# A change to a kernel

A Trainium2 kernel in Tile. Each change is traced through the code before it is run; then its result is given, and at the end why.

## The inputs

From the reference program:

~~~python
D_MODEL = 2048
BATCH = 1
SEQ = 256
DEPTH = 1
HEAD_DIM = 128
N_HEADS_A = 8
D_A = N_HEADS_A * HEAD_DIM
DILATION_PATTERNS = ((128, 1), (512, 4), (2048, 16))
N_BUCKETS = 32
MAX_DISTANCE = 2048
CHUNK = 128
N_GROUPS_B = 8
D_GROUP_B = 128
D_B = N_GROUPS_B * D_GROUP_B
D_FF = 4 * D_MODEL
D_IN = 3 * D_A + 2 * D_B + 2 * D_MODEL
SPLITS = tuple(np.cumsum([D_A, D_A, D_A, D_B, D_B, D_MODEL]).tolist())
ALPHA = (2 * DEPTH) ** 0.25
BETA = (8 * DEPTH) ** -0.25
LN_EPS = 1e-5
NEG_INF = -1e30
kernel_name = "hybrid_dilated_attn_gmlp_block"
_first_inputs = setup_inputs
_narrow_inputs = setup_inputs
~~~

The reference program's inputs, by name, type and shape:

~~~text
x: float32 [1, 256, 2048]
w_in: float32 [1, 2048, 9216]
rel_bias: float32 [32, 8]
ln_v_gain: float32 [1, 1024]
ln_v_bias: float32 [1, 1024]
w_spatial: float32 [1, 8, 128, 128]
b_spatial: float32 [1, 8, 128]
w_proj_a: float32 [1, 1024, 2048]
w_proj_b: float32 [1, 1024, 2048]
w_out: float32 [1, 2048, 2048]
ln1_gain: float32 [1, 2048]
ln1_bias: float32 [1, 2048]
w_ff1: float32 [1, 2048, 8192]
b_ff1: float32 [1, 8192]
w_ff2: float32 [1, 8192, 2048]
b_ff2: float32 [1, 2048]
ln2_gain: float32 [1, 2048]
ln2_bias: float32 [1, 2048]
~~~

## The kernel

This version passes the check below.

~~~python
import math
from contextlib import ExitStack
import numpy as np
import concourse.bass as bass
import concourse.tile as tile
from concourse import mybir
from concourse.masks import make_identity
from concourse._compat import with_exitstack
F32 = mybir.dt.float32
F32R = mybir.dt.float32r
I32 = mybir.dt.int32
AF = mybir.ActivationFunctionType
ALU = mybir.AluOpType
AX = mybir.AxisListType
P = 128
S = 256
NT = S // P
D = 2048
H = 8
DH = 128
DA = H * DH
G = 8
DB = G * 128
FF = 4 * D
CW = 512
KC = 4
KH = 2
NRAW = 3
RING = tuple(f"R{i}" for i in range(6))
LOOK = len(RING) - 1
NCT = CW // P
WARM = (256, 256, 256, 128)
EARLY = 3
NBUCKET = 32
MAXDIST = 2048
ALPHA = 2.0 ** 0.25
EPS = 1e-5
NEG = -1e30
SCALE = DH ** -0.5
PATTERNS = ((128, 1), (512, 4), (2048, 16))
MAGIC = 0x5F3759DF
def shape_constants():
    m = np.arange(384)
    n = 255 - m
    nf = np.maximum(n, 1).astype(np.float32)
    ex = NBUCKET // 2
    large = ex + (np.log(nf / np.float32(ex)) / np.float32(math.log(MAXDIST / ex))
                  * np.float32(NBUCKET - ex)).astype(np.int32)
    bucket = np.where(n < ex, np.maximum(n, 0), np.minimum(large, NBUCKET - 1))
    def count(k):
        return sum(((k >= 0) & (k % d == 0) & (k <= w)).astype(np.float32) for w, d in PATTERNS)
    oh = np.zeros((P, 384), np.float32)
    oh[bucket, 383 - m] = 1.0
    oh[NBUCKET, 383 - m] = np.where(count(n) > 0, 0.0, NEG)
    mult = count(128 + np.arange(P)[:, None] - np.arange(256)[None, :])
    return oh, mult.astype(np.float32)
@with_exitstack
def block_kernel(ctx: ExitStack, tc: tile.TileContext, xT, x, w_in, rel_bias, lnv_g, lnv_b, wsT, b_sp,
                 w_pa, w_pb, w_out, ln1_g, ln1_b, ln1_gT, ln1_bT, w_ff1, b_ff1, w_ff2, b_ff2, ln2_g, ln2_b,
                 c_oh, c_mult, out):
    nc = tc.nc
    big = ctx.enter_context(tc.tile_pool(name="big", bufs=1))
    raws = ctx.enter_context(tc.tile_pool(name="raws", bufs=NRAW))
    work = ctx.enter_context(tc.tile_pool(name="work", bufs=2))
    small = ctx.enter_context(tc.tile_pool(name="small", bufs=2))
    dram = ctx.enter_context(tc.tile_pool(name="dram", bufs=1, space=bass.MemoryType.DRAM))
    ps = ctx.enter_context(tc.tile_pool(name="ps", bufs=6, space=bass.MemoryType.PSUM))
    psx = ctx.enter_context(tc.tile_pool(name="psx", bufs=2, space=bass.MemoryType.PSUM))
    ctx.enter_context(tc.manual_schedule())
    def f32(ap):
        return ap.bitcast(F32)
    def bcast(src, n, off=0):
        return bass.AP(tensor=src.tensor, offset=src.offset + off, ap=[[0, P], [1, n]])
    def hilo(hi, lo, src):
        nc.scalar.activation(hi, src, AF.Copy)
        nc.vector.tensor_tensor(lo, src, f32(hi), op=ALU.subtract)
    chunks, pieces, steps = [], [], []
    raw_t, load_with, split_with, load_post = {}, {}, {}, {}
    free = []
    state = dict(split=0)
    class Group:
        def __init__(self, src, col, nk, act, mode, evac, row=0, tags=(), early=None, after=None):
            self.src, self.col, self.nk, self.act, self.mode, self.evac = src, col, nk, act, mode, evac
            self.row, self.tags, self.early, self.after = row, tags, early, after
            self.p = {}
    def add_pieces(g, sizes=None, cs=None):
        out = []
        for c in cs or range(g.nk // KC):
            r0 = g.row + c * KC * P
            chunks.append(g.src[r0:r0 + KC * P, g.col:g.col + CW].rearrange("(k p) n -> p k n", p=P))
            k0 = 0
            for n in (sizes or {}).get(c, (KH,) * (KC // KH)):
                out.append(len(pieces))
                pieces.append(dict(g=g, chunk=len(chunks) - 1, k0=k0, k=c * KC + k0, n=n, last=k0 + n == KC, uses=0))
                k0 += n
        return out
    def add_step(piece, part, first=False, last=False):
        pieces[piece]["uses"] += 1
        steps.append((piece, part, first, last))
        return len(steps) - 1
    def add_group(g, sizes=None):
        hs = add_pieces(g, sizes)
        for h in hs:
            add_step(h, "all", h == hs[0], h == hs[-1])
    def issue_load(j):
        if j >= len(chunks):
            return
        raw_t[j] = raws.tile([P, KC, CW], F32, name="raw")
        parts = [(h["k0"], h["n"]) for h in pieces if h["chunk"] == j] if j < 4 else [(0, KC)]
        for k0, n in parts:
            nc.sync.dma_start(raw_t[j][:, k0:k0 + n, :], chunks[j][:, k0:k0 + n, :])
            if j in load_with:
                load_with[j](k0, n)
    lows = []
    def emit_low(h):
        sl = raw_t[h["chunk"]][:, h["k0"]:h["k0"] + h["n"], :]
        nc.vector.tensor_tensor(h["lo"], sl, f32(h["hi"]), op=ALU.subtract)
        if h["last"]:
            issue_load(h["chunk"] + NRAW)
            for f in load_post.pop(h["chunk"], []):
                f()
    def emit_lows(n):
        for _ in range(n):
            emit_low(lows.pop(0))
    def emit_splits():
        while state["split"] < len(pieces):
            h = pieces[state["split"]]
            early = h["g"].early
            if lows and early is None:
                return
            tags = h["g"].tags
            tag = next((t for t in free if t in tags), None) or next((t for t in free if t in RING), None)
            if tag is None:
                return
            free.remove(tag)
            if h["chunk"] in split_with:
                split_with[h["chunk"]](h["k0"], h["n"])
            n = h["n"]
            t = big.tile([P, 2, KH, CW], F32R, name="w2", tag=tag)
            h["tag"], h["hi"], h["lo"] = tag, t[:, 0, :n, :], t[:, 1, :n, :]
            sl = raw_t[h["chunk"]][:, h["k0"]:h["k0"] + n, :]
            nc.scalar.activation(h["hi"], sl, AF.Copy)
            state["split"] += 1
            if early is not None and h["k"] >= early * KH:
                lows.append(h)
            else:
                emit_low(h)
    def bank(g, i):
        if i not in g.p:
            g.p[i] = ps.tile([P, CW], F32, name="mm")
        return g.p[i]
    def run_step(s):
        piece, part, first, last = steps[s]
        h = pieces[piece]
        g, n, k0 = h["g"], h["n"], h["k"]
        hi, lo = h["hi"], h["lo"]
        if g.mode == "as":
            toks = range(NT) if part == "all" else [part]
            if n == 1:
                ps_ = [bank(g, i) for i in toks]
                av = g.act(k0)
                a = [[av[:, e * S + i * P:e * S + (i + 1) * P] for e in range(2)] for i in toks]
                for i in toks:
                    nc.tensor.matmul(ps_[i], a[i][0], hi[:, 0], start=first, stop=False)
                    nc.tensor.matmul(ps_[i], a[i][1], hi[:, 0], start=False, stop=False)
                for i in toks:
                    nc.tensor.matmul(ps_[i], a[i][0], lo[:, 0], start=False, stop=False)
            for i in toks if n > 1 else ():
                t, cs = (i[0], slice(i[1] * S, (i[1] + 1) * S)) if isinstance(i, tuple) else (i, slice(0, CW))
                p = bank(g, i)[:, cs]
                for kk in range(n):
                    av = g.act(k0 + kk)
                    ah, al = av[:, t * P:(t + 1) * P], av[:, S + t * P:S + (t + 1) * P]
                    nc.tensor.matmul(p, ah, hi[:, kk, cs], start=first and kk == 0, stop=False)
                    nc.tensor.matmul(p, ah, lo[:, kk, cs], start=False, stop=False)
                    nc.tensor.matmul(p, al, hi[:, kk, cs], start=False, stop=last and kk == n - 1)
        else:
            toks = {"lo01": (0, 1), "lo23": (2, 3)}.get(part, range(NCT))
            for ot in toks:
                p = bank(g, ot)
                ws_ = slice(ot * P, (ot + 1) * P)
                for kk in range(n):
                    av = g.act(k0 + kk)
                    st, en = first and kk == 0, last and kk == n - 1
                    if part == "all":
                        nc.tensor.matmul(p, hi[:, kk, ws_], av, start=st, stop=False)
                    if part in ("all", "lo01", "lo23"):
                        nc.tensor.matmul(p[:, :S], lo[:, kk, ws_], av[:, :S], start=False, stop=en)
                    if part in (0, 1):
                        ts = slice(part * P, (part + 1) * P)
                        nc.tensor.matmul(p.rearrange("p (a t) -> p a t", a=2)[:, :, ts], hi[:, kk, ws_],
                                         av.rearrange("p (a t) -> p a t", a=2)[:, :, ts], start=st, stop=False)
        h["uses"] -= 1
        if h["uses"] == 0:
            free.append(h["tag"])
        if last:
            for i in toks:
                g.evac(i, g.p.pop(i))
            if g.after and not g.p:
                g.after()
    later, rounds = [], []
    def halves(p, bias=None):
        t = work.tile([P, S], F32, name="half", tag="half", bufs=3)
        if bias is None:
            nc.scalar.activation(t, p[:, S:], AF.Copy)
        else:
            nc.scalar.activation(t, p[:, S:], AF.Identity, bias=bias)
        s = work.tile([P, S], F32, name="sum", tag="sum", bufs=7)
        nc.vector.tensor_tensor(s, p[:, :S], t, op=ALU.add)
        return s
    def quads(name, tags):
        return [big.tile([P, 4, 2 * S], F32R, name=f"{name}{i}", tag=t) for i, t in enumerate(tags)]
    xs = quads("xs", [f"S1{i}" for i in range(4)])
    qT = big.tile([P, H, S], F32, name="qT", tag="A0")
    kT = big.tile([P, H, S], F32, name="kT", tag="A1")
    vN = big.tile([P, NT, DA], F32, name="vN", tag="A2")
    Bt = big.tile([P, H, S], F32, name="Bt", tag="A3")
    attnT = quads("attnT", ["A4", "A5"])
    vb = big.tile([P, NT, DB], F32, name="vb", tag="S5")
    lnv = big.tile([P, 2, DB], F32, name="lnv", tag="S6")
    wb = big.tile([P, 2, G, P], F32, name="wb", tag="W")
    ws, bsp = wb[:, 0], wb[:, 1]
    mult = big.tile([P, S], F32, name="mult")
    ident = big.tile([P, P], F32, name="ident")
    bff1 = big.tile([P, FF // P], F32, name="bff1")
    gb1 = big.tile([P, 2, D // P], F32, name="gb1")
    c15 = big.tile([P, 1], F32, name="c15")
    tiles = {}
    def bias_rows():
        rb = work.tile([P, P], F32, name="rb", tag="pt")
        oh = work.tile([P, 384], F32, name="oh", tag="e")
        nc.gpsimd.memset(rb, 0.0)
        nc.gpsimd.memset(rb[NBUCKET:NBUCKET + 1, :H], 1.0)
        nc.sync.dma_start(rb[:NBUCKET, :H], rel_bias)
        nc.sync.dma_start(oh, c_oh)
        tiles["rb"], tiles["oh"] = rb, oh
    def bias_toeplitz():
        pr = psx.tile([P, CW], F32, name="aux")
        nc.tensor.matmul(pr[:, :384], tiles["rb"], tiles["oh"], start=True, stop=True)
        rows = work.tile([H, 384], F32, name="rows", tag="s")
        nc.scalar.activation(rows, pr[:H, :384], AF.Copy)
        scr = dram.tile([H, 384], F32, name="scr")
        nc.gpsimd.dma_start(scr, rows)
        base = scr[:, :]
        nc.gpsimd.dma_start(Bt, bass.AP(tensor=base.tensor, offset=base.offset + 1,
                                        ap=[[1, P], [384, H], [1, S]]))
    att = {}
    def attn_scores(h):
        p = psx.tile([P, CW], F32, name="aux")
        nc.tensor.matmul(p[:, :P], qT[:, h, :P], kT[:, h, :P], start=True, stop=True)
        nc.tensor.matmul(p[:, P:P + S], qT[:, h, P:], kT[:, h, :], start=True, stop=True)
        s = work.tile([P, P + S], F32, name="s", tag="s")
        ng = small.tile([P, NT], F32, name="ng")
        den = small.tile([P, NT], F32, name="den")
        for t, (sl, bt) in enumerate(((slice(0, P), Bt[:, h, P - 1::-1]), (slice(P, P + S), Bt[:, h, ::-1]))):
            nc.vector.scalar_tensor_tensor(s[:, sl], p[:, sl], SCALE, bt, op0=ALU.mult, op1=ALU.add)
            nc.vector.tensor_reduce(ng[:, t:t + 1], s[:, sl], axis=AX.X, op=ALU.max, negate=True)
        e = work.tile([P, P + S], F32, name="e", tag="e")
        for t, (sl, mu) in enumerate(((slice(0, P), mult[:, P:]), (slice(P, P + S), mult))):
            nc.scalar.activation(e[:, sl], s[:, sl], AF.Exp, bias=ng[:, t:t + 1])
            nc.vector.scalar_tensor_tensor(s[:, sl], e[:, sl], 1.0, mu, op0=ALU.mult, op1=ALU.mult,
                                           accum_out=den[:, t:t + 1])
        rec = small.tile([P, NT], F32, name="rec")
        nc.vector.reciprocal(rec, den)
        for t, sl in enumerate((slice(0, P), slice(P, P + S))):
            nc.vector.tensor_scalar(e[:, sl], s[:, sl], rec[:, t:t + 1], None, op0=ALU.mult)
        att[h] = e
    def attn_transpose(h):
        e = att[h]
        p = psx.tile([P, CW], F32, name="aux")
        for c in range(3):
            nc.tensor.transpose(p[:, c * P:(c + 1) * P], e[:, c * P:(c + 1) * P], ident)
        pt = work.tile([P, P + S], F32, name="pt", tag="pt")
        nc.scalar.activation(pt, p[:, :P + S], AF.Copy)
        att[h] = pt
    def attn_values(h):
        pt = att.pop(h)
        p = psx.tile([P, CW], F32, name="aux")
        nc.tensor.matmul(p[:, :S], vN[:, 0, h * DH:(h + 1) * DH], pt[:, :S], start=True, stop=False)
        nc.tensor.matmul(p[:, P:S], vN[:, 1, h * DH:(h + 1) * DH], pt[:, S:], start=False, stop=True)
        d = attnT[h // 4][:, h % 4, :]
        hilo(d[:, :S], d[:, S:], p[:, :S])
    def rsqrt(var, n):
        v = small.tile([P, n], F32, name="rv")
        hv = small.tile([P, n], F32, name="rh")
        y = small.tile([P, n], F32, name="ry")
        t = small.tile([P, n], F32, name="rt")
        nc.vector.tensor_scalar(v, var, EPS, None, op0=ALU.add)
        nc.vector.tensor_scalar(hv, var, EPS, -0.5, op0=ALU.add, op1=ALU.mult)
        nc.vector.tensor_scalar(y.bitcast(I32), v.bitcast(I32), -0.5, float(MAGIC), op0=ALU.mult, op1=ALU.add)
        for _ in range(3):
            if n == 1:
                nc.vector.scalar_tensor_tensor(t, y, hv, y, op0=ALU.mult, op1=ALU.mult)
            else:
                nc.vector.tensor_tensor(t, y, y, op=ALU.mult)
                nc.vector.tensor_tensor(t, t, hv, op=ALU.mult)
            nc.vector.scalar_tensor_tensor(y, t, 1.5, y, op0=ALU.add, op1=ALU.mult)
        return y
    def rsqrt_act(var):
        v, hv, y, t = (small.tile([P, 1], F32, name=n) for n in ("rv", "rh", "ry", "rt"))
        nc.vector.tensor_scalar(v, var, EPS, None, op0=ALU.add)
        nc.vector.tensor_scalar(hv, var, EPS, -0.5, op0=ALU.add, op1=ALU.mult)
        nc.vector.tensor_scalar(y.bitcast(I32), v.bitcast(I32), -0.5, float(MAGIC), op0=ALU.mult, op1=ALU.add)
        for _ in range(3):
            nc.scalar.activation(t, y, AF.Copy, scale=hv)
            nc.scalar.activation(t, t, AF.Identity, scale=y, bias=c15)
            nc.scalar.activation(y, y, AF.Copy, scale=t)
        return y
    def ln_stats(t):
        mv = small.tile([P, 2], F32, name="mv", bufs=4)
        nc.vector.bn_aggr(mv, tiles["st"][:, t, :, :].rearrange("p a b -> p (a b)"))
        tiles["mv", t], tiles["r", t] = mv, rsqrt(mv[:, 1:2], 1)
    def ln_v_stats():
        st = tiles["vst"]
        mv = small.tile([P, NT, 2], F32, name="mvv")
        for t in range(NT):
            nc.vector.bn_aggr(mv[:, t, :], st[:, t, :, :].rearrange("p a b -> p (a b)"))
        tiles["vmv"], tiles["vr"] = mv, rsqrt(mv[:, :, 1], NT)
    def ln_v(t, c):
        mv, r = tiles["vmv"], tiles["vr"]
        sl = slice(c * CW, (c + 1) * CW)
        nc.vector.scalar_tensor_tensor(vb[:, t, sl], vb[:, t, sl], mv[:, t, 0:1], lnv[:, 0, sl],
                                       op0=ALU.subtract, op1=ALU.mult)
        nc.vector.scalar_tensor_tensor(vb[:, t, sl], vb[:, t, sl], r[:, t:t + 1], lnv[:, 1, sl],
                                       op0=ALU.mult, op1=ALU.add)
    def gmlp(g):
        uT = tiles["uT"]
        if g == 0:
            tiles["gmlpT"] = quads("gmlpT", ["S40", "S41"])
        p = psx.tile([P, CW], F32, name="aux")
        for c in range(NT):
            nc.tensor.matmul(p[:, c * P:(c + 1) * P], vb[:, c, g * P:(g + 1) * P], ws[:, g, :],
                             start=True, stop=True)
        z = work.tile([P, NT, P], F32, name="z", tag="half", bufs=3)
        nc.vector.tensor_tensor(z, p[:, :S].rearrange("p (c i) -> p c i", c=NT),
                                bsp[:, g:g + 1, :].to_broadcast([P, NT, P]), op=ALU.add)
        zz = work.tile([P, S], F32, name="zz", tag="sum", bufs=7)
        nc.vector.tensor_tensor(zz, z.rearrange("p c i -> p (c i)"), uT[:, g, :], op=ALU.mult)
        d = tiles["gmlpT"][g // 4][:, g % 4, :]
        rounds.append((hilo, d[:, :S], d[:, S:], zz))
    def ev_qk(dst, base):
        def ev(ot, p):
            t = work.tile([P, S], F32, name="half", tag="half", bufs=3)
            nc.scalar.activation(t, p[:, S:], AF.Copy)
            nc.vector.tensor_tensor(dst[:, base + ot, :], p[:, :S], t, op=ALU.add)
        return ev
    def ev_v(base):
        def ev(ot, p):
            nc.scalar.activation(vN[:, ot, base:base + CW], p, AF.Copy)
        return ev
    def ev_vb(c):
        def ev(ot, p):
            if c == 0 and ot == 0:
                tiles["vst"] = small.tile([P, NT, 2, 6], F32, name="vst", bufs=1)
            d = vb[:, ot, c * CW:(c + 1) * CW]
            nc.scalar.activation(d, p, AF.Gelu_apprx_tanh)
            nc.vector.bn_stats(tiles["vst"][:, ot, c, :], d)
        return ev
    def ev_u(base):
        def fin(ot, s):
            if base + ot == 0:
                tiles["uT"] = big.tile([P, G, S], F32, name="uT", tag="S6")
            nc.scalar.activation(tiles["uT"][:, base + ot, :], s, AF.Gelu_apprx_tanh)
        def ev(ot, p):
            later.append((fin, ot, halves(p)))
        return ev
    def ev_gate(w, g):
        def fin(ot, s):
            if w == 0 and ot == 0:
                tiles["G", g] = big.tile([P, 2, NCT, S], F32, name="gate", tag=f"A{g}")
            nc.scalar.activation(tiles["G", g][:, w, ot, :], s, AF.Sigmoid)
        def ev(ot, p):
            later.append((fin, ot, halves(p)))
        return ev
    def ev_ya(g):
        def fin(ot, s):
            gt = tiles["G", g]
            nc.vector.tensor_tensor(gt[:, 0, ot, :], gt[:, 0, ot, :], s, op=ALU.mult)
        def ev(ot, p):
            later.append((fin, ot, halves(p)))
        return ev
    def ev_yb(g):
        def fin(ot, s):
            if g == 0 and ot == 0:
                tiles["merged"] = quads("merged", [f"S1{i}" for i in range(4)])
            gt, d = tiles["G", g], tiles["merged"][g][:, ot, :]
            nc.vector.tensor_tensor(s, s, gt[:, 1, ot, :], op=ALU.mult)
            nc.vector.tensor_tensor(s, s, gt[:, 0, ot, :], op=ALU.add)
            rounds.append((hilo, d[:, :S], d[:, S:], s))
        def ev(ot, p):
            later.append((fin, ot, halves(p)))
        return ev
    def start_residual():
        for t in range(NT):
            tiles["y", t] = big.tile([P, D], F32, name="y", tag=f"S4{t}")
            nc.gpsimd.dma_start(tiles["y", t], x[t * P:(t + 1) * P, :])
        tiles["st"] = small.tile([P, NT, 4, 6], F32, name="st")
    def ev_out(c):
        def ev(t, p):
            y = tiles["y", t][:, c * CW:(c + 1) * CW]
            nc.vector.scalar_tensor_tensor(y, y, ALPHA, p, op0=ALU.mult, op1=ALU.add)
            nc.vector.bn_stats(tiles["st"][:, t, c, :], y)
            if c == 3:
                ln_stats(t)
                for k in range(4 if t == 0 else 1):
                    normalise(t, k)
        return ev
    def normalise(t, c):
        z = tiles["y", t][:, c * CW:(c + 1) * CW]
        if t == 0 or c == 0:
            nc.vector.tensor_scalar(z, z, tiles["mv", t][:, 0:1], tiles["r", t], op0=ALU.subtract, op1=ALU.mult)
            if t == 1:
                neg = tiles["neg", t] = small.tile([P, 1], F32, name="neg")
                nc.vector.scalar_tensor_tensor(neg, tiles["mv", t][:, 0:1], -1.0, tiles["r", t],
                                               op0=ALU.mult, op1=ALU.mult)
        else:
            nc.scalar.activation(z, z, AF.Identity, bias=tiles["neg", t], scale=tiles["r", t])
    def ln1_part(t, c):
        if t == 0 and c == 0:
            tiles["hT"] = quads("hT", ["S5", "A4", "A5", "W"])
        p = psx.tile([P, CW], F32, name="aux")
        for kk in range(4):
            k = c * 4 + kk
            nc.tensor.transpose(p[:, kk * P:(kk + 1) * P], tiles["y", t][:, k * P:(k + 1) * P], ident)
        if c < 3 and t == 1:
            normalise(t, c + 1)
        for e in range(2):
            hf = work.tile([P, 2, P], F32, name="hf", tag="se"[e])
            for kk in range(2):
                k = c * 4 + 2 * e + kk
                src, gn, bn = p[:, (2 * e + kk) * P:(2 * e + kk + 1) * P], gb1[:, 0, k:k + 1], gb1[:, 1, k:k + 1]
                if e:
                    nc.vector.tensor_scalar(hf[:, kk, :], src, gn, bn, op0=ALU.mult, op1=ALU.add)
                else:
                    nc.scalar.activation(hf[:, kk, :], src, AF.Identity, bias=bn, scale=gn)
            d = tiles["hT"][c][:, 2 * e:2 * e + 2, :]
            hi, lo = d[:, :, t * P:(t + 1) * P], d[:, :, S + t * P:S + (t + 1) * P]
            if e:
                nc.vector.tensor_copy(hi, hf)
            else:
                nc.scalar.activation(hi, hf, AF.Copy)
            nc.vector.tensor_tensor(lo, hf, f32(hi), op=ALU.subtract)
    def load_wide(key, src, tag):
        tiles[key] = big.tile([P, D], F32, name="wide", tag=tag)
        nc.sync.dma_start(tiles[key], bcast(src, D))
    def residual2(c, part):
        sl = slice(c * CW, (c + 1) * CW)
        bb = tiles["b_ff2"][:, sl]
        if part == 0:
            nc.vector.scalar_tensor_tensor(bb, tiles["ln1_b"][:, sl], ALPHA, bb, op0=ALU.mult, op1=ALU.add)
        else:
            y = tiles["y", part - 1][:, sl]
            nc.vector.scalar_tensor_tensor(y, y, ALPHA, tiles["ln1_g"][:, sl], op0=ALU.mult, op1=ALU.mult)
            nc.vector.tensor_tensor(y, y, bb, op=ALU.add)
    def ev_ff1(f):
        def fin(ot, s):
            if ot == 0:
                tiles["a", f] = big.tile([P, NCT, 2 * S], F32R, name="a", tag=f"A{f % 4}")
            a = tiles["a", f]
            q = work.tile([P, S], F32, name="sq", tag="sum", bufs=7)
            nc.vector.scalar_tensor_tensor(q, s, 0.0, s, op0=ALU.max, op1=ALU.mult)
            rounds.append((hilo, a[:, ot, :S], a[:, ot, S:], q))
        def ev(ot, p):
            k = f * NCT + ot
            later.append((fin, ot, halves(p, bff1[:, k:k + 1])))
        return ev
    NB = FF // 1024
    LATE = ("A4", "A5", "W", "S10", "S11", "S12")
    def ev_ff2(blk, c):
        def ev(i, p):
            t, half = i if isinstance(i, tuple) else (i, None)
            y = tiles["y", t][:, c * CW:(c + 1) * CW]
            if blk == NB - 1 and c == 0:
                tiles["st2", t] = small.tile([P, 8, 6], F32, name="st2")
            if half is None:
                nc.vector.tensor_tensor(y, y, p, op=ALU.add)
            else:
                ys = y[:, half * S:(half + 1) * S]
                nc.vector.tensor_tensor(ys, ys, p[:, half * S:(half + 1) * S], op=ALU.add)
            if blk == NB - 1:
                for e in range(2) if half is None else (half,):
                    nc.vector.bn_stats(tiles["st2", t][:, 2 * c + e, :], y[:, e * S:(e + 1) * S])
                if c == 3 and half in (None, 1):
                    (ln2_last if t == NT - 1 else ln2_stats)(t)
        return ev
    def ln2_stats(t):
        mv = small.tile([P, 2], F32, name="mv", bufs=4)
        nc.vector.bn_aggr(mv, tiles["st2", t].rearrange("p a b -> p (a b)"))
        tiles["mv2", t], tiles["r2", t] = mv, rsqrt(mv[:, 1:2], 1)
    def ln2_scale(t, c):
        sl = slice(c * CW, (c + 1) * CW)
        z = tiles["y", t][:, sl]
        nc.vector.scalar_tensor_tensor(z, z, tiles["mv2", t][:, 0:1], tiles["ln2_g"][:, sl],
                                       op0=ALU.subtract, op1=ALU.mult)
    def ln2_shift(t, c, parts=1):
        w = CW // parts
        for k in range(parts):
            sl = slice(c * CW + k * w, c * CW + (k + 1) * w)
            z = tiles["y", t][:, sl]
            nc.vector.scalar_tensor_tensor(z, z, tiles["r2", t], tiles["ln2_b"][:, sl], op0=ALU.mult, op1=ALU.add)
            nc.sync.dma_start(out[t * P:(t + 1) * P, sl], z)
    def ln2_block(t, c):
        ln2_scale(t, c)
        ln2_shift(t, c)
    def ln2_last(t):
        mv = small.tile([P, 2], F32, name="mv", bufs=4)
        nc.vector.bn_aggr(mv, tiles["st2", t].rearrange("p a b -> p (a b)"))
        tiles["mv2", t] = mv
        r = tiles["r2", t] = rsqrt_act(mv[:, 1:2])
        pb = {}
        for c in (3,):
            pb[c] = psx.tile([P, CW], F32, name="aux")
            nc.tensor.matmul(pb[c], ident, tiles["ln2_b"][:, c * CW:(c + 1) * CW], start=True, stop=False)
        warm = ps.tile([P, CW], F32, name="mm")
        for _ in range(3):
            nc.tensor.matmul(warm, ident, tiles["ln2_b"][:, :CW], start=True, stop=True)
        for c in (3, 2, 0, 1):
            ln2_scale(t, c)
        dg = work.tile([P, P], F32, name="dg", tag="half", bufs=3)
        nc.scalar.activation(dg, ident, AF.Copy, scale=r)
        for c in (3,):
            sl = slice(c * CW, (c + 1) * CW)
            z = tiles["y", t][:, sl]
            nc.tensor.matmul(pb[c], dg, z, start=False, stop=True)
            nc.scalar.activation(z, pb[c], AF.Copy)
            nc.scalar.dma_start(out[t * P:(t + 1) * P, sl], z)
        ln2_shift(t, 2)
        ln2_shift(t, 0)
        ln2_shift(t, 1, 2)
    def quad(key):
        return lambda k: tiles[key][k // 4][:, k % 4, :]
    tiles["xs"], tiles["attnT"] = xs, attnT
    actx = quad("xs")
    side = {}
    def at(s, f, *a):
        side.setdefault(s, []).append((f, a))
    o_q, o_k, o_v = 0, DA, 2 * DA
    o_u, o_vb, o_ga, o_gb = 3 * DA, 3 * DA + DB, 3 * DA + 2 * DB, 3 * DA + 2 * DB + D
    gs = [Group(w_in, o_v + i * CW, 16, actx, "as", ev_v(i * CW)) for i in range(2)]
    for c in range(4):
        for g in gs:
            hs = add_pieces(g, {0: (1,) * KC} if g is gs[0] else None, (c,))
            for h in hs:
                add_step(h, "all", c == 0 and h == hs[0], c == 3 and h == hs[-1])
    for i in range(2):
        add_group(Group(w_in, o_q + i * CW, 16, actx, "ws", ev_qk(qT, i * NCT)))
    for i in range(2):
        add_group(Group(w_in, o_k + i * CW, 16, actx, "ws", ev_qk(kT, i * NCT)))
    at(len(steps) - 10, bias_toeplitz)
    s_att = len(steps)
    for h in range(H):
        at(s_att + 1 + 2 * h, attn_scores, h)
        at(s_att + 4 + 2 * h, attn_transpose, h)
        at(s_att + 6 + 2 * h, attn_values, h)
    for i in range(2):
        add_group(Group(w_in, o_vb + i * CW, 16, actx, "as", ev_vb(i)))
    at(len(steps), ln_v_stats)
    for i in range(4):
        at(len(steps) + 1 + i, ln_v, i % 2, i // 2)
    for i in range(2):
        add_group(Group(w_in, o_u + i * CW, 16, actx, "ws", ev_u(i * NCT)))
    for g in range(G):
        at(len(steps) + 3 + 2 * g, gmlp, g)
    for i in range(4):
        add_group(Group(w_in, o_ga + i * CW, 16, actx, "ws", ev_gate(0, i)))
    for i in range(4):
        add_group(Group(w_in, o_gb + i * CW, 16, actx, "ws", ev_gate(1, i)))
    for i in range(4):
        add_group(Group(w_pa, i * CW, 8, quad("attnT"), "ws", ev_ya(i)))
        add_group(Group(w_pb, i * CW, 8, quad("gmlpT"), "ws", ev_yb(i), after=start_residual if i == 3 else None))
    for i in range(3):
        add_group(Group(w_out, i * CW, 16, quad("merged"), "as", ev_out(i)))
    spare = ("A0", "A1", "A2", "A3", "S6")
    wide = tuple(f"S1{i}" for i in range(4))
    at(len(steps), free.extend, spare)
    g = Group(w_out, 3 * CW, 16, quad("merged"), "as", ev_out(3), tags=spare)
    hs = add_pieces(g)
    for t in range(NT):
        for h in hs:
            s = add_step(h, t, h == hs[0], h == hs[-1])
        for c in range(4):
            at((s + 4 + c + (c == 3)) if t == 0 else s + 5 + 2 * c, ln1_part, t, c)
    at(s + 9, free.extend, wide)
    at(s + 6, emit_lows, 1)
    for i in range(8 - EARLY - 1):
        at(s + 12 + i, emit_lows, 1)
    g = Group(w_ff1, 0, 16, quad("hT"), "ws", ev_ff1(0), tags=spare, early=EARLY)
    hs = add_pieces(g)
    for part in (0, 1, "lo01", "lo23"):
        for h in hs:
            s = add_step(h, part, part == 0 and h == hs[0], part not in (0, 1) and h == hs[-1])
    def ff1(f):
        add_group(Group(w_ff1, f * CW, 16, quad("hT"), "ws", ev_ff1(f), tags=wide if f == 1 else ()))
    def ff2(blk, c):
        return Group(w_ff2, c * CW, 8, lambda k: tiles["a", 2 * blk + k // NCT][:, k % NCT, :], "as",
                     ev_ff2(blk, c), row=blk * 1024, tags=LATE if blk == NB - 1 else ())
    ff1(1)
    s = len(steps)
    for i in range(4):
        for j in range(3):
            at(s + 13 + 3 * i + j, residual2, i, j)
    for b in range(1, NB):
        j = len(chunks)
        ff1(2 * b)
        ff1(2 * b + 1)
        if b == 1:
            for i, a in enumerate((("ln1_b", ln1_b, "S11"), ("b_ff2", b_ff2, "S10"), ("ln1_g", ln1_g, "S12"))):
                load_post[j + 2 * i] = [lambda a=a: load_wide(*a)]
        elif b < 4:
            load_post[j] = [lambda a=(("ln2_b", ln2_b, "S6"), ("ln2_g", ln2_g, "S13"))[b - 2]: load_wide(*a)]
        if b == NB - 1:
            at(len(steps), free.extend, LATE[:3])
        for c in range(4):
            add_group(ff2(b - 1, c))
    add_group(ff2(NB - 1, 0))
    hss = [add_pieces(ff2(NB - 1, c)) for c in range(1, 4)]
    for part, hs in ((0, hss[0]), (0, hss[1]), (0, hss[2]), (1, hss[0]), (1, hss[1]), ((1, 0), hss[2]), ((1, 1), hss[2])):
        for h in hs:
            s = add_step(h, part, h == hs[0], h == hs[-1])
        if part == 0 and hs is hss[2]:
            for c in range(4):
                at(s + 1 + 2 * c, ln2_block, 0, c)
    xr = xT.rearrange("(k p) s -> p k s", p=P)
    xraw = [big.tile([P, 8, S], F32, name="xraw", tag=f"S4{i}") for i in range(2)]
    def load_x(c):
        def f(k0, n):
            k = (c % 2) * 4 + k0
            nc.sync.dma_start(xraw[c // 2][:, k:k + n, :], xr[:, c * 4 + k0:c * 4 + k0 + n, :])
        return f
    def split_x(c):
        def f(k0, n):
            if c == 0:
                ks = [(k0, n)]
            else:
                ks = [(0, KC)] if k0 == 0 else []
            for k, m in ks:
                src = xraw[c // 2][:, (c % 2) * 4 + k:(c % 2) * 4 + k + m, :]
                hi, lo = xs[c][:, k:k + m, :S], xs[c][:, k:k + m, S:]
                nc.vector.tensor_copy(hi, src)
                nc.vector.tensor_tensor(lo, src, f32(hi), op=ALU.subtract)
        return f
    load_with.update({2 * c: load_x(c) for c in range(4)})
    split_with.update({2 * c: split_x(c) for c in range(4)})
    free.extend(RING)
    for j in range(NRAW):
        issue_load(j)
    idle = vb.rearrange("p t n -> p (t n)")
    nc.gpsimd.memset(idle[:, :S], 0.0)
    warm = psx.tile([P, CW], F32, name="aux")
    for w in WARM:
        nc.tensor.matmul(warm[:, :w], idle[:, :P], idle[:, :w], start=True, stop=True)
    make_identity(nc, ident)
    nc.gpsimd.memset(c15, 1.5)
    wide_loads = [(lnv[:, i, :], bcast(s, DB)) for i, s in enumerate((lnv_g, lnv_b))]
    wide_loads += [(ws, wsT), (bsp.rearrange("p g i -> p (g i)"), bcast(b_sp, DB)), (bff1, b_ff1),
                   (gb1[:, 0, :], ln1_gT), (gb1[:, 1, :], ln1_bT), (mult, c_mult)]
    for i, (d, s) in enumerate(wide_loads):
        load_post[7 + i] = [lambda d=d, s=s: nc.sync.dma_start(d, s)]
    load_post[6] = [bias_rows]
    def mask_spatial():
        nc.gpsimd.affine_select(ws, ws, pattern=[[0, G], [1, P]], compare_op=ALU.is_ge, fill=0.0,
                                base=0, channel_multiplier=-1)
    at(s_att, mask_spatial)
    for s in range(len(steps)):
        for f, a in side.get(s, []):
            if f == free.extend:
                f(*a)
        emit_splits()
        for _ in range(len(rounds)):
            f, *a = rounds.pop(0)
            f(*a)
        for _ in range(1 + (len(later) > 4) if later else 0):
            f, *a = later.pop(0)
            f(*a)
        run_step(s)
        for f, a in side.get(s, []):
            if f != free.extend:
                f(*a)
_OUTS = [((S, D), 'float32')]
def kernel(**inputs):
    import concourse.bacc as _bacc
    from concourse.bass_utils import run_bass_kernel_spmd as _run
    a = {k: np.asarray(v) for k, v in inputs.items()}
    oh, mult = shape_constants()
    c = np.ascontiguousarray
    feeds = [
        ("xT", c(a["x"][0].T)), ("x", c(a["x"][0])), ("w_in", c(a["w_in"][0])), ("rel_bias", c(a["rel_bias"])),
        ("lnv_g", c(a["ln_v_gain"][0])), ("lnv_b", c(a["ln_v_bias"][0])),
        ("wsT", c(a["w_spatial"][0].transpose(2, 0, 1))), ("b_sp", c(a["b_spatial"][0].reshape(-1))),
        ("w_pa", c(a["w_proj_a"][0])), ("w_pb", c(a["w_proj_b"][0])), ("w_out", c(a["w_out"][0])),
        ("ln1_g", c(a["ln1_gain"][0])), ("ln1_b", c(a["ln1_bias"][0])),
        ("ln1_gT", c(a["ln1_gain"][0].reshape(D // P, P).T)), ("ln1_bT", c(a["ln1_bias"][0].reshape(D // P, P).T)),
        ("w_ff1", c(a["w_ff1"][0])), ("b_ff1", c(a["b_ff1"][0].reshape(FF // P, P).T)),
        ("w_ff2", c(a["w_ff2"][0])), ("b_ff2", c(a["b_ff2"][0])),
        ("ln2_g", c(a["ln2_gain"][0])), ("ln2_b", c(a["ln2_bias"][0])),
        ("c_oh", oh), ("c_mult", mult),
    ]
    nc = _bacc.Bacc("TRN2", target_bir_lowering=False, num_devices=1, dynamic_dma_scratch_size=8192)
    arrays, args = {}, []
    for name, v in feeds:
        arrays[f"in_{name}_dram"] = v
        args.append(nc.dram_tensor(f"in_{name}_dram", v.shape, mybir.dt.from_np(v.dtype), kind="ExternalInput").ap())
    args.append(nc.dram_tensor("out_0_dram", (S, D), F32, kind="ExternalOutput").ap())
    with tile.TileContext(nc) as tc:
        block_kernel(tc, *args)
    r = _run(nc, [arrays], core_ids=[0])
    return r.results[0]["out_0_dram"].reshape(1, S, D)
~~~

## The check

Each version is built for the chip and then run in the instruction-level simulator with its race detector on. The run must end, and the outputs must be finite and agree with the reference within bounds. A version can fail by a data race, a semaphore race, a deadlock, NaN or inf, wrong values, a read of memory that it has not written, or a refusal by the build. The simulator fills memory that was never written with NaN and refuses most reads of bytes that still belong to an earlier tile. Tile gives a tile its slot at its first write; tiles of one tag take their slots in the order in which the code first writes them, while other ready work may be reordered; a deadlock over slots is found when the kernel is built.

## Change 1, to the kernel above

~~~diff
--- before.py
+++ after.py
@@ -29,6 +29,8 @@
 RING = tuple(f"R{i}" for i in range(6))
 LOOK = len(RING) - 1
 NCT = CW // P
+ORDER = ("F F F P1 F P1 F F F P5 F P5 F F F P6 F P6 F P3 P3 F P7 F P7 F "
+         "E P2 E P2 E E P4 E P4 E E E").split()
 WARM = (256, 256, 256, 128)
 EARLY = 3
 NBUCKET = 32
@@ -94,6 +96,12 @@
                 pieces.append(dict(g=g, chunk=len(chunks) - 1, k0=k0, k=c * KC + k0, n=n, last=k0 + n == KC, uses=0))
                 k0 += n
         return out
+    def add_held(g, key, done=None):
+        out = []
+        for k0 in range(0, KC, KH):
+            out.append(len(pieces))
+            pieces.append(dict(g=g, chunk=None, held=key, done=done, k0=k0, k=k0, n=KH, last=k0 + KH == KC, uses=0))
+        return out
     def add_step(piece, part, first=False, last=False):
         pieces[piece]["uses"] += 1
         steps.append((piece, part, first, last))
@@ -112,10 +120,16 @@
             if j in load_with:
                 load_with[j](k0, n)
     lows = []
+    def source(h):
+        t = tiles[h["held"]] if h["chunk"] is None else raw_t[h["chunk"]]
+        return t[:, h["k0"]:h["k0"] + h["n"], :]
     def emit_low(h):
-        sl = raw_t[h["chunk"]][:, h["k0"]:h["k0"] + h["n"], :]
+        sl = source(h)
         nc.vector.tensor_tensor(h["lo"], sl, f32(h["hi"]), op=ALU.subtract)
-        if h["last"]:
+        if h["last"] and h["chunk"] is None:
+            if h["done"]:
+                h["done"]()
+        elif h["last"]:
             issue_load(h["chunk"] + NRAW)
             for f in load_post.pop(h["chunk"], []):
                 f()
@@ -138,8 +152,7 @@
             n = h["n"]
             t = big.tile([P, 2, KH, CW], F32R, name="w2", tag=tag)
             h["tag"], h["hi"], h["lo"] = tag, t[:, 0, :n, :], t[:, 1, :n, :]
-            sl = raw_t[h["chunk"]][:, h["k0"]:h["k0"] + n, :]
-            nc.scalar.activation(h["hi"], sl, AF.Copy)
+            nc.scalar.activation(h["hi"], source(h), AF.Copy)
             state["split"] += 1
             if early is not None and h["k"] >= early * KH:
                 lows.append(h)
@@ -154,6 +167,21 @@
         h = pieces[piece]
         g, n, k0 = h["g"], h["n"], h["k"]
         hi, lo = h["hi"], h["lo"]
+        if g.mode == "sum":
+            if first:
+                sums["p"] = psx.tile([P, CW], F32, name="aux")
+            p = sums["p"]
+            for kk in range(n):
+                ah, al = g.act(k0 + kk)
+                nc.tensor.matmul(p, ah, hi[:, kk], start=first and kk == 0, stop=False)
+                nc.tensor.matmul(p, ah, lo[:, kk], start=False, stop=False)
+                nc.tensor.matmul(p, al, hi[:, kk], start=False, stop=last and kk == n - 1)
+            h["uses"] -= 1
+            if h["uses"] == 0:
+                free.append(h["tag"])
+            if last:
+                g.evac(p)
+            return
         if g.mode == "as":
             toks = range(NT) if part == "all" else [part]
             if n == 1:
@@ -198,7 +226,7 @@
                 g.evac(i, g.p.pop(i))
             if g.after and not g.p:
                 g.after()
-    later, rounds = [], []
+    later, rounds, sums = [], [], {}
     def halves(p, bias=None):
         t = work.tile([P, S], F32, name="half", tag="half", bufs=3)
         if bias is None:
@@ -452,20 +480,131 @@
             y = tiles["y", part - 1][:, sl]
             nc.vector.scalar_tensor_tensor(y, y, ALPHA, tiles["ln1_g"][:, sl], op0=ALU.mult, op1=ALU.mult)
             nc.vector.tensor_tensor(y, y, bb, op=ALU.add)
+    def sum_of_acts(f, ot, q):
+        if f % 2 == 0:
+            return
+        if ot == 0:
+            for i in range(2):
+                tiles["ca", i] = big.tile([P, 2, NCT, 2, P], F32R, name="ca", tag=("S6", "S13")[i])
+        q0, t0, t1 = tiles["q", ot], slice(0, P), slice(P, S)
+        cb = work.tile([P, 4, P], F32, name="cb", tag="pt")
+        nc.vector.tensor_tensor(cb[:, 0], q0[:, t1], q[:, t1], op=ALU.subtract)
+        nc.vector.tensor_tensor(cb[:, 2], q0[:, t0], q0[:, t1], op=ALU.subtract)
+        nc.vector.tensor_tensor(cb[:, 1], cb[:, 0], q0[:, t0], op=ALU.subtract)
+        nc.vector.tensor_tensor(cb[:, 3], q[:, t0], cb[:, 1], op=ALU.add)
+        for i in range(2):
+            d = tiles["ca", i][:, :, ot]
+            rounds.append((hilo, d[:, :, 0], d[:, :, 1], cb[:, 2 * i:2 * i + 2]))
     def ev_ff1(f):
         def fin(ot, s):
             if ot == 0:
                 tiles["a", f] = big.tile([P, NCT, 2 * S], F32R, name="a", tag=f"A{f % 4}")
             a = tiles["a", f]
-            q = work.tile([P, S], F32, name="sq", tag="sum", bufs=7)
+            summed = f // 2 in SUMMED
+            if summed and f % 2 == 0:
+                q = tiles["q", ot] = work.tile([P, S], F32, name="q0", tag="es"[ot // 2])
+            else:
+                q = work.tile([P, S], F32, name="sq", tag="sum", bufs=7)
             nc.vector.scalar_tensor_tensor(q, s, 0.0, s, op0=ALU.max, op1=ALU.mult)
             rounds.append((hilo, a[:, ot, :S], a[:, ot, S:], q))
+            if summed:
+                sum_of_acts(f, ot, q)
         def ev(ot, p):
             k = f * NCT + ot
             later.append((fin, ot, halves(p, bff1[:, k:k + 1])))
         return ev
     NB = FF // 1024
-    LATE = ("A4", "A5", "W", "S10", "S11", "S12")
+    SUMMED = range(1, NB - 1)
+    def held_load(blk, i):
+        def block(r, c):
+            r0 = blk * 1024 + r * CW
+            return w_ff2[r0:r0 + CW, c * CW:(c + 1) * CW].rearrange("(k p) n -> p k n", p=P)
+        tiles["b", i] = big.tile([P, KC, CW], F32, name="held", tag=("S10", "S11")[i])
+        nc.gpsimd.dma_start(tiles["b", i], block(0, i))
+        if i == 1:
+            nc.gpsimd.dma_start(tiles["b", 1], block(1, 1), accum_op=ALU.add)
+    def held_add(blk, r, c):
+        def f():
+            r0 = blk * 1024 + r * CW
+            nc.gpsimd.dma_start(tiles["b", 0], w_ff2[r0:r0 + CW, c * CW:(c + 1) * CW]
+                                .rearrange("(k p) n -> p k n", p=P), accum_op=ALU.add)
+        return f
+    def products(blk):
+        def plain(r, t):
+            def f(k):
+                v = tiles["a", 2 * blk + r][:, k, :]
+                return v[:, t * P:(t + 1) * P], v[:, S + t * P:S + (t + 1) * P]
+            return f
+        def summed(i):
+            def f(k):
+                v = tiles["ca", i // 2][:, i % 2, k]
+                return v[:, 0], v[:, 1]
+            return f
+        def ev(into):
+            def f(p):
+                if isinstance(into, tuple):
+                    d = tiles["y", into[0]][:, into[1] * CW:(into[1] + 1) * CW]
+                else:
+                    if ("acc", into) not in tiles:
+                        if "acc" not in tiles:
+                            tiles["acc"] = big.tile([P, 4, CW], F32, name="acc", tag="S12")
+                        d = tiles["acc", into] = tiles["acc"][:, into]
+                        nc.scalar.activation(d, p, AF.Copy)
+                        return
+                    d = tiles["acc", into]
+                nc.vector.tensor_tensor(d, d, p, op=ALU.add)
+            return f
+        more = blk + 1 in SUMMED
+        out = {}
+        for name, act, b, done, into in (
+                ("P1", plain(0, 0), 0, held_add(blk, 0, 1), 0),
+                ("P5", summed(0), 0, held_add(blk, 1, 1), 1),
+                ("P6", summed(1), 0, held_add(blk, 1, 0), 2),
+                ("P3", summed(3), (1, 1), None, (0, 1)),
+                ("P7", summed(2), 1, (lambda: held_load(blk + 1, 1)) if more else None, 3),
+                ("P2", plain(1, 0), (1, 0), None, (0, 0)),
+                ("P4", plain(1, 1), 0, (lambda: held_load(blk + 1, 0)) if more else None, (1, 0))):
+            if isinstance(b, int):
+                g = Group(None, 0, KC, act, "sum", ev(into))
+                out[name] = lambda g=g, b=b, done=done: add_held(g, ("b", b), done)
+            else:
+                g = Group(w_ff2, b[1] * CW, KC, act, "sum", ev(into), row=blk * 1024 + b[0] * CW)
+                out[name] = lambda g=g: add_pieces(g)
+        return out
+    def collect(i):
+        y = [[tiles["y", t][:, c * CW:(c + 1) * CW] for c in range(2)] for t in range(NT)]
+        p1, p5, p6, p7 = (tiles["acc"][:, k] for k in range(4))
+        d, a, b, op = ((y[0][0], y[0][0], p1, ALU.add), (y[0][1], y[0][1], p5, ALU.add), (p1, p1, p6, ALU.add),
+                       (y[0][1], y[0][1], p1, ALU.subtract), (p7, p7, p1, ALU.add), (y[1][0], y[1][0], p7, ALU.add),
+                       (y[1][1], y[1][1], p5, ALU.add), (y[1][1], y[1][1], p7, ALU.subtract))[i]
+        nc.vector.tensor_tensor(d, a, b, op=op)
+    def mixed(b):
+        made = {"F": [ff1_group(2 * b), ff1_group(2 * b + 1)], "E": [ff2(b - 1, c) for c in (2, 3)]}
+        prods = products(b - 1)
+        if b - 1 == SUMMED[0]:
+            for i in range(2):
+                at(len(steps) - 7, held_load, b - 1, i)
+        left = {}
+        queue = {"F": [], "E": []}
+        for name in ORDER:
+            if name in prods:
+                if name not in left:
+                    hs = prods[name]()
+                    left[name] = [(h, h == hs[0], h == hs[-1]) for h in hs]
+                q = left[name]
+            else:
+                q = queue[name]
+                if not q:
+                    g = made[name].pop(0)
+                    for c in range(g.nk // KC):
+                        q.append((g, c, None))
+                if q[0][2] is None:
+                    g, c, _ = q.pop(0)
+                    hs = add_pieces(g, None, (c,))
+                    q[:0] = [(h, c == 0 and h == hs[0], c == g.nk // KC - 1 and h == hs[-1]) for h in hs]
+            h, f, l = q.pop(0)
+            add_step(h, "all", f, l)
+    LATE = ("A4", "A5", "W", "S5", "S10", "S11")
     def ev_ff2(blk, c):
         def ev(i, p):
             t, half = i if isinstance(i, tuple) else (i, None)
@@ -589,6 +728,8 @@
     for part in (0, 1, "lo01", "lo23"):
         for h in hs:
             s = add_step(h, part, part == 0 and h == hs[0], part not in (0, 1) and h == hs[-1])
+    def ff1_group(f):
+        return Group(w_ff1, f * CW, 16, quad("hT"), "ws", ev_ff1(f))
     def ff1(f):
         add_group(Group(w_ff1, f * CW, 16, quad("hT"), "ws", ev_ff1(f), tags=wide if f == 1 else ()))
     def ff2(blk, c):
@@ -601,17 +742,21 @@
             at(s + 13 + 3 * i + j, residual2, i, j)
     for b in range(1, NB):
         j = len(chunks)
+        if b - 1 in SUMMED:
+            mixed(b)
+            continue
         ff1(2 * b)
         ff1(2 * b + 1)
         if b == 1:
             for i, a in enumerate((("ln1_b", ln1_b, "S11"), ("b_ff2", b_ff2, "S10"), ("ln1_g", ln1_g, "S12"))):
                 load_post[j + 2 * i] = [lambda a=a: load_wide(*a)]
-        elif b < 4:
-            load_post[j] = [lambda a=(("ln2_b", ln2_b, "S6"), ("ln2_g", ln2_g, "S13"))[b - 2]: load_wide(*a)]
-        if b == NB - 1:
-            at(len(steps), free.extend, LATE[:3])
         for c in range(4):
             add_group(ff2(b - 1, c))
+    at(len(steps), free.extend, LATE[:4])
+    for i, a in enumerate((("ln2_b", ln2_b, "S6"), ("ln2_g", ln2_g, "S13"))):
+        load_post[len(chunks) + i] = [lambda a=a: load_wide(*a)]
+    for i in range(8):
+        at(len(steps) + i // 2, collect, i)
     add_group(ff2(NB - 1, 0))
     hss = [add_pieces(ff2(NB - 1, c)) for c in range(1, 4)]
     for part, hs in ((0, hss[0]), (0, hss[1]), (0, hss[2]), (1, hss[0]), (1, hss[1]), ((1, 0), hss[2]), ((1, 1), hss[2])):
~~~

### Trace

1. The hunks in order.
 - `ORDER`: a 38-entry step pattern.
 - `add_held` makes pieces with `chunk=None`. `source` and `emit_low` read `tiles[held]`, and `done` fires after the last low.
 - `run_step` gains mode "sum", which uses one `psx` bank "aux".
 - `sum_of_acts` writes `ca` (tags S6, S13, 8 KiB each) through `cb` (tag "pt"). `q0` goes to tags "e" and "s".
 - `held_load`/`held_add`: gpsimd DMAs, some accumulating, into S10 and S11.
 - `products`, `collect` and `mixed`: seven products per block, `acc` in S12.
 - `LATE` swaps S12 for S5. The ln2 loads move behind the loop.

2. Is the algebra right? With tokens as rows, q0 holds A11 and A21, and q holds A12 and A22. `cb[0]`=A21-A22, `cb[1]`=A21-A22-A11, `cb[2]`=A11-A21, `cb[3]`=A12+A21-A22-A11. The b0 tile is B11 for P1, +B12 for P5 (`held_add(blk, 0, 1)`), +B22 for P6, +B21 for P4. The b1 tile is B12+B22 for P7. P3 uses B22 and P2 uses B21, by `(1, 1)` and `(1, 0)`.
 - C11 = P1+P2.
 - C12 = P5+P3-P1-P6. P5-P6 = -(A21-A22)B22 + A11(B11+B12+B22). Adding P3 and subtracting P1 leaves A11·B12+A12·B22.
 - C21 = P1+P6+P7+P4 = A21·B11-A22(B11+B12+B22)+P4 = A21·B11+A22·B21.
 - C22 = P5-(P1+P6+P7) = A21·B12+A22·B22.
 All four are right. `collect` does these in order: y00+=p1, y01+=p5, p1+=p6, y01-=p1, p7+=p1, y10+=p7, y11+=p5, y11-=p7. P2, P3 and P4 go straight into y.

3. Do the step counts match? F appears 3+1+3+1+3+1+1+1+1+1 = 16 times. Two ff1 groups of 4 chunks and 2 pieces need 16. E appears 8 times, and two ff2 groups of 2 chunks need 8. Each product appears twice, for pieces k=0 and k=2. No product opens before the previous one closes, so the single `sums["p"]` suffices and two "aux" slots serve. `first and kk == 0` starts each bank, and F and E accumulate in `ps` banks, so no start flag clears another group's bits.

4. Can a step run before its piece is split? At the first F of chunk 1 both pieces are added, then P1a and P1b, so P1a runs before the second F piece. One R tag is held a step longer, out of six. Every later crossing has the same depth, so `h["hi"]` exists when run. `h["chunk"] in split_with` is false for None, and `issue_load` is reached only for real chunks, in ascending chunk order.

5. Are the held tiles loaded before their first split? Let s be the step after ff1(1). ff1(2), ff1(3) and four ff2(0,c) take 8+8+16, so mixed(2) begins at s+32 and `held_load` runs after step s+25. S10 and S11 hold b_ff2 and ln1_b, last read by `residual2` at s+13+9+2 = s+24. P1a is piece 4 of mixed(2) and is split near s+31 with six R tags. So both orders hold. Middle trip, b=4: P4's last low calls `held_load(blk + 1, 0)`, emitted before mixed(5)'s P1 split. Last trip: `more` is false for blk=6, so nothing is loaded.

6. Do the accumulating DMAs race? `held_add` is emitted after both P1 halves have been read by ScalarE and VectorE, and P5's split is emitted after it. These are tracked accesses to one tile, so Tile draws the write-after-read, write-after-write and read-after-write waits. The Trainium skill's DMA page warns that an accumulate beside another access of the same bytes loses writes unless the earlier semaphore is awaited. Within `held_load` the plain load and the add overlap fully, so Tile's wait stands there too. That page also ties DMA accumulate to GpSimd, which is the issuer here. The base bytes come from the load, not from unwritten memory.

7. Slots of `ca`. f odd, ot 0 runs in the step after F16. P7's second step precedes F16, so all reads of the old `ca` (P5, P6, P3, P7) are already emitted. The first `ca` follows ff1(3), at about s+16. S6 and S13 last held weight pieces of ff1(0) and ff1(1), used before s. No later group asks for spare or wide tags, so no weight piece takes S6, S12 or S13 again.

8. Could ln2_b reach S6 before P6, or ln2_g reach S13 before P7? Its first chunk then splits as soon as all mixed(7) pieces are split, with at most about six steps left of 38. P7's last step is index 23, so its reads come earlier in code. P4 and P7 splits of the held tiles also come earlier, so S10 and S11 release. No cycle forms.

9. Work slots. `q0` uses "e" for ot 0,1 and "s" for ot 2,3, two buffers each, and is consumed by the odd group's fins before the next even group. `ln1_part` is finished long before f=2. `cb` has two "pt" buffers. At most two fins run per step, and `rounds` drains before the next, so no wait points forward. "sum" loses one allocation per even fin. `a` tags: a[2b] replaces a[2b-4], whose readers ended in trip b-1.

10. Does `collect` meet the statistics? ff2(7,0) evacuates at its fourth step and calls `bn_stats` on column block 0. Collects 0 and 5, which touch it, run after steps 0 and 2. Collects 6 and 7 run after that step but touch y11, whose statistics are taken much later. `acc` sits in S12 after `residual2` finished with ln1_g at s+24, and P1's first evacuation is in mixed(2). Each acc quarter is first written by the ScalarE copy, then added to.

11. Space, in bytes. 21 tags of 8192 are 172032, and raws 24576, giving 196608. mult, ident, bff1, gb1 and c15 add 1952. work: half 3072, sum 7168, e 3072, s 3072, and pt now 2×2048 = 4096, so 20480. small, padded to 32: seven tags of 64 are 448, plus mv 128, mvv 64, vst 96, st 384, neg 64, st2 384, so 1568. The total is 220608. 224 KiB less the 8192 scratch is 221184, so 576 remain. It fits narrowly; any constants the builder places are not printed.

12. Operand legality. `ca` slices `v[:, 0]` are F32R [128,128], stationary, with unit inner step. `d[:, :, 0]` is [128,2,128] and matches `cb[:, 2i:2i+2]`. VectorE evacuations have one PSUM input. GpSimd touches SBUF and DRAM only. The held DMAs have 2 KiB runs, 512 of them, fewer than the 1024 of the Bt load.

13. Weighing. No fault is found. Cancellation in the product sums stays at fp32 level with the three-pass split. The riskiest new access is the accumulating DMA into b0 between splits, closed by the `done` call after the last low together with Tile's tracking. The residual risks are the 576-byte margin and the accumulate DMA form. The forecast is a pass.

Verdict before the run: it passes the check (chance of passing: 83 in 100).

### Result

The version passed the check. It also gave the right result on a Trainium2 chip.

## Why change 1 passed

A near version deadlocked:

~~~text
DeadlockException: Deadlock detected!
Tile w2_10597 (needed by I-10598, InstActivation from kernel.py::155) is waiting for a slot of tag 'S12' of pool 'big' (bufs=1); all of that tag's slots are held by acc_6498.
Tile raw_10610 (needed by I-10611, InstDMACopy from kernel.py::119) is waiting for a slot of tag 'raw' (without tag= or offset=, a tile's tag is its name) of pool 'raws' (bufs=3); all of that tag's slots are held by raw_10549, raw_10585, raw_10593.
If the tiles on a line above must be live at the same time, raise bufs= for their tag or give some of them another tag.
  line 849, in kernel: with tile.TileContext(nc) as tc:
~~~

From that version to this one:

~~~diff
--- before.py
+++ after.py
@@ -492,5 +492,5 @@
         nc.vector.tensor_tensor(cb[:, 2], q0[:, t0], q0[:, t1], op=ALU.subtract)
         nc.vector.tensor_tensor(cb[:, 1], cb[:, 0], q0[:, t0], op=ALU.subtract)
-        nc.vector.scalar_tensor_tensor(cb[:, 3], q[:, t0], -1.0, cb[:, 1], op0=ALU.mult, op1=ALU.subtract)
+        nc.vector.tensor_tensor(cb[:, 3], q[:, t0], cb[:, 1], op=ALU.add)
         for i in range(2):
             d = tiles["ca", i][:, :, ot]
@@ -605,5 +605,5 @@
             h, f, l = q.pop(0)
             add_step(h, "all", f, l)
-    LATE = ("A4", "A5", "W", "S10", "S11", "S12")
+    LATE = ("A4", "A5", "W", "S5", "S10", "S11")
     def ev_ff2(blk, c):
         def ev(i, p):
@@ -753,5 +753,5 @@
         for c in range(4):
             add_group(ff2(b - 1, c))
-    at(len(steps), free.extend, LATE[:3])
+    at(len(steps), free.extend, LATE[:4])
     for i, a in enumerate((("ln2_b", ln2_b, "S6"), ("ln2_g", ln2_g, "S13"))):
         load_post[len(chunks) + i] = [lambda a=a: load_wide(*a)]
~~~

The place most easily broken is tag `S12`. `acc` takes it at P1's first evacuation and is still read by `collect`, which runs after steps `len(steps) + i // 2` of the first block-7 `ff2` group.

`S12` also stands in `free`: `wide` was added there, and a used tag is appended again. Membership in `LATE` therefore decides whether a block-7 weight piece may take it.

The near version had `S12` in `LATE`. Its message shows `w2_10597`, needed by an activation, waiting for `S12`, held by `acc_6498`. In the code, `emit_splits` writes that split before the `collect` calls whose reads must end before `acc` is released. The likely cycle is that split and its low, ahead of `collect` in program order; the `raw` line is likely the stalled loads behind it.

The version here replaces `S12` by `S5`, the first `hT` quad. It is released by `LATE[:4]` only at the step after the last mixed step, when every `ff1` step has run. `S10` and `S11` stay, because the held tiles' last splits are written earlier.

The deciding rule comes from the code and message: under `tc.manual_schedule()` and with `bufs=1`, a slot holder's last read must not be written, on the same engine, behind the taker or behind work that waits for the taker. The near `cb[:, 3]` line also yields -(q + `cb[:, 1]`), the wrong sign for P3; not run.

The trace in hindsight. Step 7 decided it, with "no weight piece takes S6, S12 or S13 again". It did not name `collect` as the late reader, and no step checked the release of `S5`.

Step 7 is false in "No later group asks for spare or wide tags": the block-7 `ff2` groups ask for `S10` and `S11`, both in `wide`; step 8 then uses this.
Step 8 is false in "P7's last step is index 23": counted from 0 it is 24, with F16 at 25.
Step 4 is false in "Every later crossing has the same depth": two P3 steps fall between the 13th and 14th F.

The result settles the narrow space total and the accumulating DMA's form, both left open in step 13.

To carry over. When a change parks a long-lived tile in a tag that later weight pieces may also take, check that its last read is written before the first piece allowed to take that tag, through both `free` and the group's `tags`.
